# A change to a kernel

A Trainium2 kernel in raw Bass. Each change is traced through the code before it is run; then its result is given, and at the end why.

## The inputs

From the reference program:

~~~python
D_MODEL = 1024
BATCH = 1
SEQ = 512
DEPTH = 1
SSM_WIDTH = 512
SSM_GROUP = 16
SSM_GROUPS = SSM_WIDTH // SSM_GROUP
SSM_STATE = 64
DT_MIN = 1e-3
DT_MAX = 1e-1
N_HEADS = 8
HEAD_DIM = 64
ATTN_WIDTH = N_HEADS * HEAD_DIM
IDX_HEADS = 8
IDX_DIM = 64
TOPK_MAX = 256
Q_BLOCK = 128
N_EXPERTS = 64
TOP_K = 8
N_GROUPS = 8
TOPK_GROUPS = 4
EXPERT_DIM = 256
SHARED_DIM = 256
ROUTED_SCALE = 2.5
DISPATCH_BLOCK = 128
EPS = 1e-6
IN_SPLIT_SIZES = (SSM_WIDTH, ATTN_WIDTH, HEAD_DIM, HEAD_DIM, IDX_HEADS * IDX_DIM, IDX_DIM, IDX_HEADS, D_MODEL, D_MODEL)
IN_WIDTH = SSM_WIDTH + ATTN_WIDTH + 2 * HEAD_DIM + IDX_HEADS * IDX_DIM + IDX_DIM + IDX_HEADS + 2 * D_MODEL
kernel_name = "hybrid_s5_dsa_moe_adaln_block"
~~~

The reference program's inputs, by name, type and shape:

~~~text
x: float32 [1, 512, 1024]
c: float32 [1, 1024]
w_ada: float32 [1, 1024, 6144]
b_ada: float32 [1, 6144]
norm1_g: float32 [1, 1024]
w_in: float32 [1, 1024, 3784]
ssm_lambda_re: float32 [1, 32, 64]
ssm_lambda_im: float32 [1, 32, 64]
ssm_log_dt: float32 [1, 32]
ssm_b_re: float32 [1, 32, 64, 16]
ssm_b_im: float32 [1, 32, 64, 16]
ssm_c_re: float32 [1, 32, 16, 64]
ssm_c_im: float32 [1, 32, 16, 64]
ssm_d: float32 [1, 512]
ssm_w_glu: float32 [1, 512, 512]
ssm_b_glu: float32 [1, 512]
w_proj_ssm: float32 [1, 512, 1024]
w_proj_attn: float32 [1, 512, 1024]
w_out: float32 [1, 1024, 1024]
norm2_g: float32 [1, 1024]
w_router: float32 [1, 1024, 64]
router_bias: float32 [1, 64]
w_exp_gate: float32 [1, 64, 1024, 256]
w_exp_up: float32 [1, 64, 1024, 256]
w_exp_down: float32 [1, 64, 256, 1024]
w_sh_gate: float32 [1, 1024, 256]
w_sh_up: float32 [1, 1024, 256]
w_sh_down: float32 [1, 256, 1024]
norm_f_g: float32 [1024]
~~~

## The kernel

This version passes the check below. Parts that the changes do not touch are left out, as marked.

~~~python
import math
from contextlib import ExitStack
import concourse.bass as bass
from concourse import mybir
F32 = mybir.dt.float32
I32 = mybir.dt.int32
BF16 = mybir.dt.bfloat16
ALU = mybir.AluOpType
ACT = mybir.ActivationFunctionType
AX = mybir.AxisListType
P = 128
SEQ, DM = 512, 1024
TT, KD = SEQ // P, DM // P
G, GH, NS = 32, 16, 64
# ... lines 15 to 17 left out
NQ, QG = 4, G // 4
NH, HD = 8, 64
TOPK = min(256, SEQ // 4)
NE, EK, NGR, TG, ED = 64, 8, 8, 4, 256
EPG = NE // NGR
EPS = 1e-6
ROUTED_SCALE = 2.5
MASKED, TAKEN, LIM = -1.0e30, -3.0e38, -2.0e38
MAGIC = 12582912.0
TWO_PI = 2 * math.pi
C1 = 6.28125
# ... lines 29 to 35 stand in the diff
MAXOV = SEQ * EK // (P + 1)
XB = SEQ // P - 1
HALF = P // 2
HEAVY, WIDE = 4, 32
ORDER_OF_PASSES = "DFFDFFDHFFDFFDFFDHFFDFFDFFDHFFDFFDFFDHFFDFFDFF"
def passes_in_order():
    heavy, full, light = list(range(HEAVY)), list(range(HEAVY, WIDE)), list(range(WIDE, NE))
    loads, passes = [], []
    for kind in ORDER_OF_PASSES:
# ... lines 45 to 48 left out
        elif kind == "H":
# ... lines 50 to 56 left out
    assert sorted(loads) == list(range(NE))
# ... lines 58 to 61 left out
LOAD_OF = {j: n for n, j in enumerate(LOADS)}
FIRST_PASS, LAST_PASS = {}, {}
for _p, _units in enumerate(PASSES):
# ... lines 65 to 67 left out
O_SSM, O_Q, O_K, O_V, O_QI, O_KI, O_WI, O_GS, O_GA = 0, 512, 1024, 1088, 1152, 1664, 1728, 1736, 2760
FILL = {(0, 1): ("ga", 0), (0, 5): ("ga", 1), (1, 1): ("ga", 2), (1, 5): ("ga", 3),
        (2, 2): ("gs", 4), (2, 5): ("gs", 5), (3, 0): ("gs", 6), (3, 3): ("gs", 7)}
def groups_in_order():
# ... lines 72 to 75 left out
    o = [("lam", 0)] + [("uT", t, n) for t in range(TT) for n in range(2)] + [("mod", 0)]
    o += [("ssm", t) for t in range(TT)] + [("cT", j) for j in range(4)]
# ... lines 78 to 83 left out
    for i in range(TT):
        o += [("lg", i, 0), ("lg", i, 1)]
        for h in range(NH):
# ... lines 87 to 89 left out
            if (i, h) in FILL:
                o.append(FILL[i, h])
            if i and h == 1:
                o.append(("yaT", i - 1))
    o += [("glu", m) for m in range(4)] + [("yaT", TT - 1)] + [("ada", n) for n in range(4, 12)]
    o += [(n, d) for d in range(4) for n in ("ps", "pa")]
    o += [("ga", d) for d in range(4, 8)]
    o += [(n, d) for d in range(4, 8) for n in ("ps", "pa")]
# ... lines 98 to 103 left out
BY_VECTOR = {"cT", "K", "mod", "ada", "v1", "v2", "lg", "ps", "pa", "out", "cn", "ids", "gP", "pos", "cnt", "dn"}
ORDER = {g: n for n, g in enumerate(groups_in_order())}
# ... lines 106 to 110 left out
def stream_items():
    o = [("A", n) for n in range(4)] + [("ssm", 0), ("misc", 0), ("A", 4), ("qi", 0), ("gs", 0), ("A", 5)]
# ... lines 113 to 116 left out
ITEMS = {g: n for n, g in enumerate(stream_items())}
LAST_USE = {("ssm", 0): ("ssm", 3), ("misc", 0): ("vwT", 0), ("qi", 0): ("qiT", 3), ("q", 0): ("qT", 3),
# ... lines 119 to 121 left out
def a3(ap, n):
    return ap.rearrange("p (a b) -> p a b", a=n)
def build(nc, a, out):
    U2D = nc.dram_tensor("u2_rows", (SEQ, DM), F32, kind="Internal").ap()
    YD = nc.dram_tensor("expert_rows", (SEQ * EK, DM), F32, kind="Internal").ap()
    OVD = nc.dram_tensor("more_blocks", (MAXOV + 1, 4), I32, kind="Internal").ap()
    UD = nc.dram_tensor("u_ssm_rows", (SEQ, SW), F32, kind="Internal").ap()
    ctx = ExitStack()
    with ctx:
        def sb(name, shape, dt=F32):
            return ctx.enter_context(nc.sbuf_tensor(name, shape, dt))
# ... lines 133 to 135 left out
        H = sb("H", [P, TT, DM])
        ADA = sb("ADA", [P, 6 * DM])
        uTs = sb("uTs", [P, KD * SEQ])
        uT = a3(uTs[:, :], KD)
        XT = sb("XT", [P, TT * DM])
        qT, qiT = a3(XT[:, 0:2048], 4), a3(XT[:, 2048:4096], 4)
        unat = a3(XT[:, 2048:4096], 4)
        yT, y2T = qiT, qT
        UB = sb("UB", [P, 4096])
# ... lines 145 to 150 stand in the diff
        kiT = sb("kiT", [P, SEQ])
        vw = sb("vw", [P, TT, 72])
        GB = sb("GB", [P, DM])
        ident = sb("ident", [P, P])
        ones = sb("ones", [P, P])
# ... lines 156 to 158 left out
        csil, c_in = sm[:, 0:8], sm[:, 8:16]
# ... lines 160 to 162 left out
        shT, scT, g1T = sm[:, 252:260], sm[:, 260:268], sm[:, 268:276]
# ... lines 164 to 200 left out
        yaT = a3(work[:, 4352:6400], 4)
        sab = a3(work[:, 6400:8448], 4)
        tmpv = work[:, 8448:8960]
        sgb2 = a3(work[:, 8960:11008], 4)
        tmp2 = ADA[:, 0:512]
# ... lines 206 to 213 stand in the diff
                x_zero slot_hot list_done list_out x_tr x_out_s x_out_v gu_done g_silu h_ok hT_done hT_out expert_done
                y_out_s y_out_v ov_list ov_out ov_row ov_go ov_hot ov_ldone ov_idx ov_x ov_xt ov_xs ov_xv ov_gu
                ov_silu ov_h ov_ht ov_hts ov_y ov_yo ov_add all_added fin_add fin_sq final out_done""".split():
            S[n] = ctx.enter_context(nc.semaphore(n))
# ... lines 218 to 224 stand in the diff
        dn_in = [ctx.enter_context(nc.semaphore(f"expert_down_in{s}")) for s in range(RING)]
        def bank(g):
            return ps[ORDER[g] % NB]
        def done(eng, g):
            eng.wait_ge(S["group_done"], ORDER[g] + 1)
            return bank(g)
# ... lines 231 to 239 left out
        def arrived(eng, g):
            n = ITEMS[g]
            eng.wait_ge(s_in[n % 3], in_value[g])
            return strm[n % 3]
        def unused(eng, g):
            if g[0] == "A":
                eng.wait_ge(S["ada_sum"], g[1] + 1)
            else:
                done(eng, LAST_USE[g])
        def bc(ap, n, axis):
            shape = list(ap.shape)
            return ap.unsqueeze(axis).broadcast_to(shape[:axis] + [n] + shape[axis:])
        win_k = a["w_in"][0].rearrange("(k p) n -> p k n", p=P)
        wada_k = a["w_ada"][0].rearrange("(p k) n -> p k n", k=KD)
# ... lines 254 to 257 left out
        wgu = [ring[:, 6144 * s:6144 * s + 4096].rearrange("p (j k n) -> p k j n", j=2, k=KD) for s in slot_of]
        xg = [XT[:, 1024 * n:1024 * (n + 1)] for n in range(2)]
        xgT = [a3(XT[:, 2048 + 1024 * n:3072 + 1024 * n], KD) for n in range(2)]
# ... lines 261 to 293 left out
        gT = ADA[0:NE, 1024:1536]
# ... lines 295 to 302 left out
        HALF_ROW = EK * DM // 2
        y_part = [ring[:, HALF_ROW * n:HALF_ROW * (n + 1)] for n in range(6)] + [XT[:, :], uTs[:, :]]
        block = ctx.enter_context(nc.Block())
# ... lines 306 to 318 left out
        def _(sp):
            def load(g):
# ... lines 321 to 324 left out
                if k == "A":
                    part, j = g[1] // 4, g[1] % 4
                    sp.dma_start(a3(slot, 2), wada_k[:, 2 * j:2 * j + 2, 2048 * part:2048 * (part + 1)]).then_inc(s, 16)
                elif k in ("ssm", "qi", "q", "gs", "ga"):
                    c0 = {"ssm": O_SSM, "qi": O_QI, "q": O_Q, "gs": O_GS, "ga": O_GA}[k] + 512 * g[1]
                    sp.dma_start(a3(slot, 8), win_k[:, :, c0:c0 + 512]).then_inc(s, 16)
                elif k == "misc":
                    v = a3(slot[:, 0:8 * 200], 8)
                    for c, c0, w in ((0, O_KI, 64), (64, O_K, 128), (192, O_WI, 8)):
                        sp.dma_start(v[:, :, c:c + w], win_k[:, :, c0:c0 + w]).then_inc(s, 16)
                elif k == "glu":
                    sp.dma_start(a3(slot[:, 0:2048], 4), rows(a["ssm_w_glu"][0])).then_inc(s, 16)
                elif k == "pp":
                    for j, w in enumerate(("w_proj_ssm", "w_proj_attn")):
                        sp.dma_start(a3(slot[:, 2048 * j:2048 * (j + 1)], 4),
                                     rows(a[w][0])[:, :, 512 * g[1]:512 * (g[1] + 1)]).then_inc(s, 16)
                elif k == "out":
                    sp.dma_start(a3(slot, 8), rows(a["w_out"][0])[:, :, 512 * g[1]:512 * (g[1] + 1)]).then_inc(s, 16)
                elif k == "sh":
                    for j, w in enumerate(("w_sh_gate", "w_sh_up")):
# ... lines 345 to 348 left out
            def state_tables():
                for dst, pair in ((B1, ("ssm_b_re", "ssm_b_im")), (B2, ("ssm_b_im", "ssm_b_re"))):
                    for half, w in enumerate(pair):
                        sp.dma_start(a3(dst, G)[64 * half:64 * half + 64], a[w][0].rearrange("g p h -> p g h")).then_inc(S["bt_in"], 16)
                for j in range(4):
                    for n, pair in enumerate((("ssm_c_re", "ssm_c_im"), ("ssm_c_im", "ssm_c_re"))):
                        for half, w in enumerate(pair):
                            sp.dma_start(cn[:, 2 * j + n, 64 * half:64 * half + 64],
                                         a[w][0, 8 * j:8 * j + 8].rearrange("g h p -> (g h) p")).then_inc(S["ct_in"], 16)
                with nc.allow_non_contiguous_dma(reason="1024 values in all"):
# ... lines 359 to 373 stand in the diff
                        sp.dma_start(UB[0:NC, 512 * (7 - s):512 * (8 - s)],
                                     UD.rearrange("(c s) n -> c s n", s=CH)[:, s, :]).then_inc(S["u_chunks"], 16)
                load(g)
            def weights(w, e):
                return a[w][0][bass.ds(e, 1)].rearrange("e k n -> (e k) n").rearrange("(p k) n -> p (k n)", p=P)
# ... lines 379 to 385 left out
            sp.wait_ge(S["mixed"], KD)
# ... lines 387 to 392 left out
            done(sp, ("out", TT - 1, 1))
            load_gate_up(2, e2)
            done(sp, ("rt", 0))
            load_down(3, e3)
            done(sp, ("sh", 3))
            load_down(2, e2)
            sp.dma_start(wg[3], weights("w_exp_gate", e3)).then_inc(gu_in[3], 16)
            done(sp, ("dn", TT - 1, 1))
# ... lines 401 to 438 left out
            for t in range(TT):
                sp.wait_ge(S["final"], t + 1)
                sp.dma_start(out[0, P * t:P * (t + 1), :], H[:, t, :]).then_inc(S["out_done"], 16)
            sp.wait_ge(S["out_done"], 16 * TT)
        @block.gpsimd
        def _(pool):
            n_o = [0]
            E = nc.gpsimd
            def link(ins):
                n_o[0] += 1
                ins.then_inc(S["pool_o"], 1)
                pool.wait_ge(S["pool_o"], n_o[0])
            link(E.memset(ones[:], 1.0))
            E.affine_select(out=sg, in_=ones[:, 0:1], compare_op=ALU.is_gt, fill=-1.0, base=64, pattern=[[0, 1]], channel_multiplier=-1)
            E.affine_select(out=nsg, in_=ones[:, 0:1], compare_op=ALU.is_ge, fill=-1.0, base=-64, pattern=[[0, 1]], channel_multiplier=1)
            E.memset(W3, 0.0).then_inc(S["zeros"], 1)
# ... lines 455 to 461 left out
            E.affine_select(out=ident[:], in_=ident[:], compare_op=ALU.not_equal, fill=1.0, base=0,
                            pattern=[[-1, P]], channel_multiplier=1).then_inc(S["consts"], 1)
            pool.wait_ge(S["consts"], 1)
            E.memset(GC, 0.0)
            E.memset(GS, 0.0).then_inc(S["scan_zero"], 1)
            lr, li = lam[:, 0:32], lam[:, 32:64]
            taken(pool, ("lam", 0))
            pool.wait_ge(S["dt_exp"], 1)
# ... lines 470 to 479 left out
            sin_cos_args(E, link, A9, N9, AimS, Are).then_inc(S["angles"], 1)
            pool.wait_ge(S["sines"], 1)
# ... lines 482 to 502 left out
            pool.wait_ge(S["bt_in"], 64)
# ... lines 504 to 509 left out
            E.tensor_tensor(Zb, Zb, T512, ALU.subtract).then_inc(S["b_ok"], 1)
            pool.wait_ge(S["b_ok"], 1)
# ... lines 512 to 523 left out
            def s5_tables(q):
# ... lines 525 to 533 left out
                E.tensor_tensor(BA, BA, CA[:, 0:1024], ALU.add).then_inc(S["ba_ok"], 1)
                pool.wait_ge(S["ba_ok"], q + 1)
# ... lines 536 to 543 left out
                last.then_inc(S["ca_ok"], 1)
                pool.wait_ge(S["ca_ok"], q + 1)
# ... lines 546 to 553 left out
                last.then_inc(S["w2_ok"], 1)
                pool.wait_ge(S["w2_ok"], q + 1)
# ... lines 556 to 576 left out
            pool.dma_start(rbias, a["router_bias"][0:1, :].broadcast_to((P, NE))).then_inc(S["bias_in"], 16)
# ... lines 578 to 589 left out
            def gather(par, col, s):
                pool.sem_inc(S["pool_turn"], 1)
                E.indirect_dma_start(xg[par], None, U2D, bass.IndirectOffsetOnAxis(idx[:, col:col + 1], 0),
                                     bounds_check=SEQ - 1, oob_is_err=False).then_inc(s, 16)
            def scatter(y, col, s):
                pool.sem_inc(S["pool_turn"], 1)
# ... lines 596 to 644 left out
        def _(act):
            A = nc.scalar.activation
            n_o = [0]
            def link(ins):
                n_o[0] += 1
                ins.then_inc(S["scalar_o"], 1)
                act.wait_ge(S["scalar_o"], n_o[0])
            for j, w in enumerate(("ssm_lambda_re", "ssm_lambda_im")):
                for half in range(2):
                    act.dma_start(lamn[:, P * j + 64 * half:P * j + 64 * half + 64], a[w][0]).then_inc(S["lam_in"], 16)
            act.dma_start(dtb, a["ssm_log_dt"][0:1, :].broadcast_to((P, G))).then_inc(S["dt_in"], 16)
            with nc.allow_non_contiguous_dma(reason="1024 values"):
                act.dma_start(g1T, a["norm1_g"][0].rearrange("(k p) -> p k", p=P)).then_inc(S["g1_in"], 16)
            act.wait_ge(S["c_in"], 16)
            A(csil, c_in, ACT.Silu).then_inc(S["c_silu"], 1)
            act.wait_ge(S["dt_in"], 16)
            A(dtb, dtb, ACT.Exp).then_inc(S["dt_exp"], 1)
            takes(A(lam, done(act, ("lam", 0))[:, 0:64], ACT.Copy), ("lam", 0))
            act.wait_ge(S["x_in"], 16)
            for t in range(TT):
                link(A(UB[:, DM:2 * DM], H[:, t, :], ACT.Square, accum_out=ssq[:, t:t + 1]))
            A(junk1, ssq[:, 3:4], ACT.Copy).then_inc(S["squares"], 1)
            def root(c, count):
                act.wait_ge(S["inverse"], count)
                A(rstd[:, c], rstd[:, c], ACT.Sqrt).then_inc(S["root"], 1)
# ... lines 670 to 674 left out
            act.wait_ge(S["rstd_ok"], 1)
            for t in range(TT):
                A(ut4[:, t], H[:, t], ACT.Copy, scale=rstd[:, t:t + 1]).then_inc(S["u_tile"], 1)
# ... lines 678 to 680 left out
            act.wait_ge(S["angles"], 1)
            A(E9, E9, ACT.Exp)
            A(AimS, AimS, ACT.Sin)
            A(Are, Are, ACT.Sin).then_inc(S["sines"], 1)
# ... lines 685 to 687 left out
            def phases(q):
                act.wait_ge(S["phase_args"], q + 1)
                A(SIN, SIN, ACT.Sin)
                A(COS, COS, ACT.Sin).then_inc(S["phases"], 1)
            def arrange_u(q):
                if q == 0:
                    act.wait_ge(S["u_chunks"], 16 * CH)
                c0 = GH * QG * q
                src = UB[0:NC, :].rearrange("c (s n) -> c s n", s=CH)[:, :, c0:c0 + GH * QG]
                A(uperm.rearrange("c (g s h) -> c s g h", g=QG, s=CH), src.rearrange("c s (g h) -> c s g h", g=QG),
                  ACT.Copy).then_inc(S["u_perm"], 1)
            def s5_apply(q):
# ... lines 700 to 703 left out
                if q == 0:
                    act.wait_ge(S["zeros"], 1)
                for j in range(CH):
                    s = CH - 1 - j
                    act.dma_start(a3(W3, QG)[GH * j:GH * (j + 1), :, GH * s:P],
                                  a3(K16, QG)[:, :, 0:GH * (CH - s)]).then_inc(S["toeplitz"], 16)
# ... lines 710 to 724 left out
            act.wait_ge(S["modulation"], 1)
            taken(act, ("uT", TT - 1, 1))
            for k in range(1, KD, 2):
                A(uT[:, k], uT[:, k], ACT.Identity, scale=scT[:, k:k + 1], bias=shT[:, k:k + 1]).then_inc(S["u_ok_s"], 1)
# ... lines 729 to 784 left out
            act.wait_ge(S["bglu_in"], 16)
# ... lines 786 to 788 left out
            A(sgb2, sgb2, ACT.Sigmoid).then_inc(S["gates_ok"], 1)
            for m in range(4):
                b = done(act, ("glu", m))
# ... lines 792 to 799 left out
            act.dma_start(GB[:], a["norm2_g"][0:1, :].broadcast_to((P, DM))).then_inc(S["norm_in"], 16)
            for t in range(TT + 2):
                if t < TT:
                    act.wait_ge(S["h_out"], 2 * t + 2)
                    A(ADA[:, DM:2 * DM], H[:, t, :], ACT.Square, accum_out=ssq[:, t:t + 1]).then_inc(S["squares"], 1)
                    root(slice(t, t + 1), 2 + t)
                if t >= 2:
                    for n in range(2):
                        out_copy(("u2T", t - 2, n), uT[:, 4 * n:4 * n + 4, P * (t - 2):P * (t - 1)], view=lambda b: a3(b[:, :], 4))
            b = done(act, ("rt", 0))
# ... lines 810 to 816 left out
            act.dma_start(GB[:], a["norm_f_g"].rearrange("(a d) -> a d", a=1).broadcast_to((P, DM))).then_inc(S["norm_in"], 16)
            def copy_x(par, tr, count, s):
                act.wait_ge(tr, count)
                A(xgT[par][:, 0:4], a3(ps[1][:, :], 4), ACT.Copy).then_inc(s, 1)
            def silu(gu, count, s):
                act.wait_ge(gu, count)
                A(hg, ps[0][:, 0:ED], ACT.Silu).then_inc(s, 1)
            def result(p):
                act.wait_ge(S["expert_done"], p + 1)
                added(act, p - 2)
                A(ye[p % 2][:, 512:1024], ps[7][:, :], ACT.Copy, scale=gat[:, p % RING:p % RING + 1]).then_inc(S["y_out_s"], 1)
# ... lines 828 to 839 left out
            with act.Fori(0, 4) as ja:
                with act.If(n_ov > ja * OVG):
                    with act.Fori(0, OVG // 2) as jb:
                        jj = ja * (OVG // 2) + jb
                        for u in range(2):
                            j = jj * 2 + u
                            with act.If(n_ov > j):
# ... lines 847 to 850 left out
                                A(ye[u][:, 512:1024], ps[7][:, :], ACT.Copy, scale=gat[:, OC + u:OC + u + 1]).then_inc(S["ov_yo"], 1)
            for t in range(TT):
                act.wait_ge(S["fin_add"], t + 1)
                A(ut4[:, t], H[:, t, :], ACT.Square, accum_out=ssq[:, t:t + 1]).then_inc(S["fin_sq"], 1)
                root(slice(t, t + 1), 6 + t)
        @block.vector
        def _(dve):
            V = nc.vector
            n_o = [0]
            def link(ins):
                n_o[0] += 1
                ins.then_inc(S["vector_o"], 1)
                dve.wait_ge(S["vector_o"], n_o[0])
            def signal(ins, s, count):
                ins.then_inc(S[s], 1)
                dve.wait_ge(S[s], count)
# ... lines 867 to 884 stand in the diff
                link(V.tensor_scalar(var[:, c], ssq[:, c], 1.0 / DM, EPS, ALU.mult, ALU.add))
                V.reciprocal(rstd[:, c], var[:, c]).then_inc(S["inverse"], 1)
                dve.wait_ge(S["root"], count)
                link(V.tensor_tensor(newt[:, c], rstd[:, c], rstd[:, c], ALU.mult))
# ... lines 889 to 905 stand in the diff
                V.tensor_scalar(uT[:, k], uT[:, k], scT[:, k:k + 1], shT[:, k:k + 1], ALU.mult, ALU.add).then_inc(S["u_ok_v"], 1)
            def s5_kernel(q):
                if q:
                    dve.wait_ge(S["toeplitz"], 16 * CH * q)
                dve.wait_ge(S["dsk_in"], 16)
                link(V.tensor_tensor(a3(kd, QG), bc(ident[0:GH, 0:GH], QG, 1), bc(dsk[:, QG * q:QG * (q + 1)], GH, 2), ALU.mult))
                for n in range(2):
                    b = a3(done(dve, ("K", q, n))[0:GH, :], 4)
# ... lines 914 to 916 left out
            def s5_scan(q):
                dve.wait_ge(S["phases"], q + 1)
# ... lines 919 to 921 left out
                b = done(dve, ("v1", q))
                takes(V.tensor_tensor(Vt, b[:], COS, ALU.mult), ("v1", q))
                b = done(dve, ("v2", q))
# ... lines 925 to 931 left out
            def s5_phases(q):
                dve.wait_ge(S["b_ok"], 1)
                link(V.tensor_tensor(a3(D0, QG), bc(iota[:, 0:NC], QG, 1), bc(th[:, QG * q:QG * (q + 1)], NC, 2), ALU.mult))
                reduce_angle(V, link, D0, SIN, COS)
                signal(sin_cos_args(V, link, D0, GV, SIN, COS), "phase_args", q + 1)
            def index_scores(i):
                w = P * (i + 1)
                for h in range(NH):
# ... lines 940 to 946 left out
                    signal(ins, "relu_free", n + 1)
# ... lines 948 to 950 left out
                for _ in range(r0, r1):
                    link(V.max(top8, sc_of[i]))
                    link(V.match_replace(sc_of[i], top8, sc_of[i], TAKEN))
            dve.wait_ge(S["consts"], 1)
            for j in range(4):
# ... lines 956 to 968 stand in the diff
            s5_scan(0)
            s5_phases(1)
            s5_kernel(1)
            index_scores(3)
# ... lines 973 to 979 stand in the diff
            s5_kernel(3)
# ... lines 981 to 987 stand in the diff
                dve.wait_ge(S["prob"], NH * (i + 1))
                link(V.reciprocal(rinv[:, hd], rsum[:, hd]))
                dve.wait_ge(S["av_done"], NH * (i + 1))
                if i:
                    done(dve, ("yaT", i - 1))
                V.tensor_tensor(a3(yat, NH), a3(ps[6 + i % 2][:, :], NH), bc(rinv[:, hd], HD, 2), ALU.mult).then_inc(S["y_att"], 1)
            for i in range(TT):
# ... lines 995 to 999 left out
                for h in range(NH):
# ... lines 1001 to 1003 left out
                    if n >= 3:
                        done(dve, ("pT", (n - 3) // NH, (n - 3) % NH))
                    b = done(dve, ("lg", i, h))
                    t = tb[n % 3][:, 0:w]
                    out(V.scalar_tensor_tensor(t, b[:, 0:w], 2.0 ** (h + 1) * HD ** -0.5, Mb[i], ALU.mult, ALU.add), ("lg", i, h))
                    link(V.reduce_max(mx[:, n:n + 1], t, axis=AX.X))
# ... lines 1010 to 1028 stand in the diff
                taken(dve, ("ga", d))
                b = done(dve, ("ps", d))
                takes(V.tensor_tensor(mixT[:, d], b[:], (sgb, sgb2)[d // 4][:, d % 4], ALU.mult), ("ps", d))
                b = done(dve, ("pa", d))
                out(V.tensor_tensor(tmpv, b[:], sab[:, d % 4], ALU.mult), ("pa", d))
                signal(V.tensor_tensor(mixT[:, d], mixT[:, d], tmpv, ALU.add), "mixed", d + 1)
            dve.wait_ge(S["norm_in"], 16)
            link(V.scalar_tensor_tensor(ADA[:, 4 * DM:5 * DM], ADA[:, 4 * DM:5 * DM], 1.0, GB[:], ALU.add, ALU.mult))
            for t in range(TT):
                for n in range(2):
                    b = done(dve, ("out", t, n))
                    hh = H[:, t, 512 * n:512 * (n + 1)]
                    out(V.tensor_tensor(tmp2, b[:], ADA[:, 2 * DM + 512 * n:2 * DM + 512 * (n + 1)], ALU.mult), ("out", t, n))
                    signal(V.tensor_tensor(hh, hh, tmp2, ALU.add), "h_out", 2 * t + n + 1)
                dve.wait_ge(S["squares"], 2 + t)
                rms_scale(slice(t, t + 1), 2 + t)
                link(V.scalar_tensor_tensor(u2t4[:, t], H[:, t], rstd[:, t:t + 1], ADA[:, 4 * DM:5 * DM], ALU.mult, ALU.mult))
                signal(V.tensor_tensor(u2t4[:, t], u2t4[:, t], ADA[:, 3 * DM:4 * DM], ALU.add), "u2_tile", t + 1)
            dve.wait_ge(S["bias_in"], 16)
# ... lines 1048 to 1050 left out
            b4 = bia.rearrange("p t (g k) -> p t g k", g=NGR)
            for t in range(TT):
                for g in range(NGR):
                    ins = V.max(m2[:, t, g], b4[:, t, g])
# ... lines 1055 to 1063 left out
            link(V.tensor_tensor(wk.rearrange("p t (g k) -> p t g k", g=NGR), b4, bc(gm, EPG, 3), ALU.add))
# ... lines 1065 to 1067 left out
            signal(V.tensor_scalar(Mm, wk, LIM, None, ALU.is_lt), "chosen", 1)
# ... lines 1069 to 1075 left out
            b = done(dve, ("cn", 0))
# ... lines 1077 to 1082 left out
            def shared_hidden(m):
                b = done(dve, ("sh", 2 + m))
# ... lines 1085 to 1088 left out
            b = done(dve, ("ids", 0))
# ... lines 1090 to 1093 left out
            g = a3(done(dve, ("gP", 0))[:, 0:TT * NE], TT)
            signal(V.tensor_scalar(Mm, g, -0.5, None, ALU.is_gt), "slots", 1)
            out(V.tensor_scalar(r1, g, 0.0, None, ALU.max), ("gP", 0))
            V.tensor_tensor_scan(scr[:, 512:768], scr[:, 256:512], scr[:, 768:1024], 0.0, ALU.mult, ALU.add).then_inc(S["place_ok"], 1)
# ... lines 1098 to 1102 left out
            dve.wait_ge(S["place_ok"], 1)
# ... lines 1104 to 1130 left out
            def take_list(col, to, s, count, L=ps[5]):
# ... lines 1132 to 1136 left out
                V.scalar_tensor_tensor(idx[:, col:col + 1], L[:, 0:1], float(P), r, ALU.mult, ALU.add).then_inc(s[1], 1)
# ... lines 1138 to 1140 left out
            def copy_x(par, tr, count, s):
                dve.wait_ge(tr, count)
                V.tensor_copy(xgT[par][:, 4:8], a3(ps[2][:, :], 4)).then_inc(s, 1)
            def hidden(si, count, s):
                dve.wait_ge(si, count)
                V.tensor_tensor(hs, hg, ps[0][:, ED:2 * ED], ALU.mult).then_inc(s, 1)
            def hidden_t(ht, count, s):
                dve.wait_ge(ht, count)
                V.tensor_copy(hTe, a3(ps[3][:, 0:2 * P], 2)).then_inc(s, 1)
# ... lines 1150 to 1201 left out
            take_list(OC, None, (S["ov_em"], S["ov_idx"]), 1)
            result(NP - 1)
            copy_x(0, S["ov_xt"], 1, S["ov_xv"])
            with dve.Fori(0, 4) as ja:
                with dve.If(n_ov > ja * OVG):
                    with dve.Fori(0, OVG // 2) as jb:
                        jj = ja * (OVG // 2) + jb
                        for u in range(2):
                            j = jj * 2 + u
                            with dve.If(n_ov > j):
# ... lines 1212 to 1214 left out
                                take_list(OC + 1 - u, None, (S["ov_em"], S["ov_idx"]), j + 2)
# ... lines 1216 to 1221 left out
                                V.tensor_scalar(ye[u][:, 0:512], ps[6][:, :], gat[:, OC + u:OC + u + 1], None, ALU.mult).then_inc(S["ov_yo"], 1)
            dve.wait_ge(S["norm_in"], 32)
            for t in range(TT + 1):
                if t < TT:
                    dve.wait_ge(rows_in[2 * t + 1], 16)
                    y = y_part[2 * t + 1]
                    link(V.tensor_tensor(y[:, 0:2 * DM], y[:, 0:2 * DM], y[:, 2 * DM:4 * DM], ALU.add))
                    x = y[:, 0:DM]
                    link(V.tensor_tensor(x, x, y[:, DM:2 * DM], ALU.add))
                    dve.wait_ge(S["sums_ok"], t + 1)
                    for n in range(2):
                        c = slice(512 * n, 512 * (n + 1))
                        ins = V.tensor_tensor(x[:, c], x[:, c], ps[2 * (t % 2) + n][:, :], ALU.add)
                    signal(ins, "sums_taken", t + 1)
                    link(V.tensor_tensor(x, x, ADA[:, 5 * DM:6 * DM], ALU.mult))
                    signal(V.tensor_tensor(H[:, t], H[:, t], x, ALU.add), "fin_add", t + 1)
                if t:
                    c = slice(t - 1, t)
                    dve.wait_ge(S["fin_sq"], t)
                    rms_scale(c, 5 + t)
                    V.scalar_tensor_tensor(H[:, t - 1], H[:, t - 1], rstd[:, c], GB[:], ALU.mult, ALU.mult).then_inc(S["final"], 1)
        @block.tensor
        def _(pe):
            mm = nc.tensor.matmul
            def tr(o, i):
                k = i.shape[0]
                return nc.tensor.transpose(o, i, ident[0:k, 0:k])
            def begin(g):
                n = ORDER[g]
                assert n == begun[0], (g, n, begun[0])
                begun[0] += 1
                if n >= NB:
                    taken(pe, AT[n - NB])
                return bank(g)
            def end(ins):
                ins.then_inc(S["group_done"], 1)
            begun = [0]
            def product(g, chunks, rows_=P, cols=512):
                b = begin(g)
                for k, (l, r) in enumerate(chunks):
                    ins = mm(b[0:rows_, 0:cols], l, r, start=(k == 0), stop=(k == len(chunks) - 1))
                return ins
            pe.wait_ge(S["consts"], 1)
            pe.wait_ge(S["lam_in"], 64)
# ... lines 1266 to 1274 stand in the diff
                    for k in range(4):
                        ins = tr(b[:, P * k:P * (k + 1)], src[:, t, P * (4 * n + k):P * (4 * n + k + 1)])
                    end(ins)
            def projection_t(name, n, w, c0):
                ins = product((name, n), [(w[:, k, c0:c0 + P], uT[:, k]) for k in range(KD)])
                end(ins)
            def s5_build(q):
                pe.wait_ge(S["ba_ok"], q + 1)
                for n in range(2):
                    b = begin(("bT", q, n))
                    for g in range(4):
                        ins = tr(b[:, P * g:P * (g + 1)], BA[:, P * (4 * n + g):P * (4 * n + g + 1)])
                    end(ins)
                pe.wait_ge(S["ca_ok"], q + 1)
                for n in range(2):
                    b = begin(("K", q, n))
                    for g in range(4):
                        gg = 4 * n + g
                        CA = CAb[q % 2]
                        ins = mm(b[0:GH, P * g:P * (g + 1)], Xb[:, GH * (QG * q + gg):GH * (QG * q + gg + 1)],
                                 CA[:, 144 * gg:144 * gg + P], start=True, stop=True)
                    end(ins)
            def s5_apply(q):
                pe.wait_ge(S["u_perm"], q + 1)
                b = begin(("uc", q))
# ... lines 1300 to 1305 stand in the diff
                for g in range(QG):
                    ins = mm(b[:, NC * g:NC * (g + 1)], W1[:, P * g:P * (g + 1)], uc[:, NC * g:NC * (g + 1)], start=True, stop=True)
                end(ins)
                b = begin(("v2", q))
                for g in range(QG):
                    for half in range(2):
                        o = 64 * half
                        ins = mm(b[o:o + 64, NC * g:NC * (g + 1)], W1[:, P * g + 64 - o:P * g + P - o], uc[:, NC * g:NC * (g + 1)],
                                 start=True, stop=True)
                end(ins)
                projection_t("gs", q, a3(arrived(pe, ("gs", 0)), 8), P * q)
                pe.wait_ge(S["rotated"], q + 1)
                pe.wait_ge(S["w2_ok"], q + 1)
                pe.wait_ge(S["toeplitz"], 16 * CH * (q + 1))
                CA = CAb[q % 2]
                for n in range(2):
                    b = begin(("y", q, n))
                    for g in range(4):
                        gg = 4 * n + g
                        c, o = slice(NC * gg, NC * (gg + 1)), b[0:NC, P * g:P * (g + 1)]
                        mm(o, GC[:, c], CA[:, 144 * gg + GH:144 * (gg + 1)], start=True, stop=False)
                        mm(o, GS[:, c], W2[:, P * gg:P * (gg + 1)], start=False, stop=False)
                        ins = mm(o, uc[:, c], W3[:, P * gg:P * (gg + 1)], start=False, stop=True)
                    end(ins)
            def indexer(i):
                for h in range(NH):
# ... lines 1332 to 1350 stand in the diff
                tr(b[:, 0:P], cn[:, 2 * j])
                end(tr(b[:, P:2 * P], cn[:, 2 * j + 1]))
            w = a3(arrived(pe, ("misc", 0))[:, 0:8 * 200], 8)
            projection_t("kkT", 0, w, 0)
            end(product(("vwT", 0), [(w[:, k, P:P + 72], uT[:, k]) for k in range(KD)], rows_=72))
            taken(pe, ("vwT", 0))
            b = begin(("vw", 0))
            for t in range(TT):
                ins = tr(b[:, 72 * t:72 * (t + 1)], vwT[:, P * t:P * (t + 1)])
            end(ins)
            w = a3(arrived(pe, ("qi", 0)), 8)
            for m in range(4):
                projection_t("qiT", m, w, P * m)
            taken(pe, ("qiT", 3))
            def gates(name, half):
# ... lines 1366 to 1371 stand in the diff
            s5_apply(0)
            s5_build(1)
            indexer(3)
            s5_apply(1)
            s5_build(2)
            s5_apply(2)
            s5_build(3)
            s5_apply(3)
            w = a3(arrived(pe, ("q", 0)), 8)
            for m in range(4):
                projection_t("qT", m, w, P * m)
            taken(pe, ("y", NQ - 1, 1))
            yv = UB[0:NC, :].rearrange("c (t n) -> c t n", t=CH)
            for m in range(4):
                b = begin(("yT", m))
                for t in range(CH):
                    ins = tr(b[:, NC * t:NC * (t + 1)], yv[:, t, P * m:P * (m + 1)])
                end(ins)
            taken(pe, ("qT", 3))
            def turn_y(i):
                pe.wait_ge(S["y_att"], i + 1)
                b = begin(("yaT", i))
                for m in range(4):
                    ins = tr(b[:, P * m:P * (m + 1)], yat[:, P * m:P * (m + 1)])
                end(ins)
            for i in range(TT):
                w_ = P * (i + 1)
                def logits(h):
                    o = 64 * (h % 2)
                    end(product(("lg", i, h), [(qT[o:o + 64, h // 2, P * i:P * (i + 1)], kT[o:o + 64, 0:w_])], cols=w_))
                def values(h):
                    taken(pe, ("pT", i, h))
                    n = NH * i + h
                    for s in range(i + 1):
                        ins = mm(ps[6 + i % 2][:, HD * h:HD * (h + 1)], pTb[n % 2][:, P * s:P * (s + 1)], vw[:, s, 0:HD],
# ... lines 1407 to 1412 left out
                for h in range(NH):
# ... lines 1414 to 1416 left out
                    pe.wait_ge(S["prob"], n + 1)
                    b = begin(("pT", i, h))
                    for s in range(i + 1):
                        ins = tr(b[:, P * s:P * (s + 1)], tb[n % 3][:, P * s:P * (s + 1)])
                    end(ins)
# ... lines 1422 to 1427 stand in the diff
                        values(h - 1)
                values(NH - 1)
            taken(pe, ("yT", 3))
            w = a3(arrived(pe, ("glu", 0))[:, 0:2048], 4)
            for m in range(4):
                end(product(("glu", m), [(w[:, k, P * m:P * (m + 1)], yT[:, k]) for k in range(4)]))
            turn_y(TT - 1)
            def branches(half):
                wp = arrived(pe, ("pp", half))
                for d in range(4 * half, 4 * half + 4):
                    for name, y, o in (("ps", y2T, 0), ("pa", yaT, 2048)):
                        w = a3(wp[:, o:o + 2048], 4)
                        end(product((name, d), [(w[:, k, P * (d % 4):P * (d % 4 + 1)], y[:, k]) for k in range(4)]))
            for n in range(4, 12):
                ada(n)
# ... lines 1443 to 1447 left out
            pe.wait_ge(S["mixed"], KD)
            w = [a3(arrived(pe, ("out", n)), 8) for n in range(2)]
            for t in range(TT + 2):
                if t < TT:
                    for n in range(2):
                        end(product(("out", t, n), [(mixT[:, k, P * t:P * (t + 1)], w[n][:, k]) for k in range(KD)]))
# ... lines 1454 to 1457 left out
            wd = arrived(pe, ("shd", 0))
            wr = a3(wd[:, 2048:2560], 8)
            end(product(("rt", 0), [(wr[:, k], uT[:, k]) for k in range(KD)], rows_=NE))
            taken(pe, ("rt", 0))
            b = begin(("rtT", 0))
            for t in range(TT):
                ins = tr(b[:, NE * t:NE * (t + 1)], scT64[:, P * t:P * (t + 1)])
            end(ins)
            w = a3(arrived(pe, ("sh", 0)), 8)
# ... lines 1467 to 1469 left out
            b = begin(("cn", 0))
            for t in range(TT):
                mm(b[:, 0:NE], ones[:], Mm[:, t], start=(t == 0), stop=(t == TT - 1))
            for t in range(TT):
                ins = mm(b[0:NE, NE:NE + 1], Mm[:, t], ones[:, 0:1], start=(t == 0), stop=(t == TT - 1))
            end(ins)
            projection_t("sh", 2, w, P * 2)
            pe.wait_ge(S["ranked"], 1)
            end(product(("ids", 0), [(eid, perm)], cols=NE))
            pe.wait_ge(S["weighed"], 1)
            b = begin(("gT", 0))
            for t in range(TT):
                ins = tr(b[0:NE, P * t:P * (t + 1)], r2[:, t])
            end(ins)
            projection_t("sh", 3, w, P * 3)
            taken(pe, ("gT", 0))
            b = begin(("gP", 0))
            for t in range(TT):
                ins = mm(b[:, NE * t:NE * (t + 1)], gT[:, P * t:P * (t + 1)], perm, start=True, stop=True)
            end(ins)
            pe.wait_ge(S["slots"], 1)
            b = begin(("pos", 0))
            for t in range(TT):
                for s in range(t + 1):
                    ins = mm(b[:, NE * t:NE * (t + 1)], (ones if s < t else lower)[:], Mm[:, s], start=(s == 0), stop=(s == t))
            end(ins)
            end(product(("cnt", 0), [(ones[:], Mm[:, s]) for s in range(TT)], cols=NE))
            def make_list(par, rhs, s, L=ps[5]):
                for t in range(TT):
                    ins = mm(L[:, 0:RC], hot[par][:, t], rhs(t), start=(t == 0), stop=(t == TT - 1))
                ins.then_inc(s, 1)
            def turn_x(par, s):
                for k in range(KD):
                    ins = tr(ps[1 + k // 4][:, P * (k % 4):P * (k % 4 + 1)], xg[par].rearrange("s (p k) -> s k p", k=KD)[:, k])
# ... lines 1504 to 1617 left out
            for t in range(TT):
                if t >= 2:
                    pe.wait_ge(S["sums_taken"], t - 1)
# ... lines 1621 to 1625 left out
                ins.then_inc(S["sums_ok"], 1)
# ... lines 1627 to 1644 left out
~~~

## The check

Each version is built for the chip and then run in the instruction-level simulator with its race detector on. The run must end, and the outputs must be finite and agree with the reference within bounds. A version can fail by a data race, a semaphore race, a deadlock, NaN or inf, wrong values, a read of memory that it has not written, or a refusal by the build. The simulator fills memory that was never written with NaN and refuses most reads of bytes that still belong to an earlier tile.

## Change 1, to the kernel above

~~~diff
--- before.py
+++ after.py
@@ -29,7 +29,7 @@
 C2 = 1.9350051879882812e-03
 C3 = TWO_PI - C1 - C2
 SIN_MAX = 3.1415925
-NB = 6
+NB = 5
 RING = 4
 NEP = NE + RING
 RC = 6
@@ -145,6 +145,7 @@
         ut4 = a3(UB[:, :], TT)
         mixT = a3(UB[:, :], KD)
         vwT = ADA[0:72, 0:512]
+        ada_rows = [ADA[:, 2048:2560], ADA[:, 4096:4608], ADA[:, 4608:5120]]
         scT64 = ADA[0:NE, 1024:1536]
         u2t4 = a3(XT[:, :], TT)
         kT = sb("kT", [P, SEQ])
@@ -206,8 +207,8 @@
         sgb = a3(ADA[:, 0:2048], 4)
         ps = [ctx.enter_context(nc.psum_tensor(f"ps{b}", [P, 512], F32)) for b in range(8)]
         S = {}
-        for n in """x_in c_in b_in norm_in lam_in ct_in bt_in dt_in dsk_in bglu_in bias_in consts ada_zero
-                c_silu dt_exp angles sines squares u_tile ada_sum pool_turn u_perm inverse root empties ov_em b_ok ba_ok ca_ok w2_ok phase_args phases zeros place_ok sums_ok sums_taken scan_zero g1_in rstd_ok modulation u_ok_v u_ok_s gates_ok toeplitz
+        for n in """x_in c_in b_in norm_in lam_in ct_in bt_in dt_in dsk_in bglu_in bias_in consts
+                c_silu dt_exp angles sines squares u_tile ada_sum ada_row pool_turn u_perm inverse root empties ov_em b_ok ba_ok ca_ok w2_ok phase_args phases zeros place_ok sums_ok sums_taken scan_zero g1_in rstd_ok modulation u_ok_v u_ok_s gates_ok toeplitz
                 u_rows u_chunks rotated relu_free causal dist t_max prob av_done y_att y2_ok mixed h_out
                 u2_tile u2_rows masks chosen ranked weighed ids_ok slots shared hbase heads
                 group_done out_scalar out_vector vector_o scalar_o pool_o
@@ -218,7 +219,7 @@
         y_added = [ctx.enter_context(nc.semaphore(f"y_added{n}")) for n in range(2)]
         ov_w = [ctx.enter_context(nc.semaphore(f"ov_weights{n}")) for n in range(2)]
         gathered = [ctx.enter_context(nc.semaphore(f"gathered{n}")) for n in range(2)]
-        b_in = [ctx.enter_context(nc.semaphore(f"b_in{n}")) for n in range(2)]
+        b_in = [ctx.enter_context(nc.semaphore(f"b_in{n}")) for n in range(3)]
         rows_in = [ctx.enter_context(nc.semaphore(f"rows_in{n}")) for n in range(2 * TT)]
         s_in = [ctx.enter_context(nc.semaphore(f"stream_in{s}")) for s in range(3)]
         gu_in = [ctx.enter_context(nc.semaphore(f"expert_gate_up_in{s}")) for s in range(RING)]
@@ -359,15 +360,20 @@
                     sp.dma_start(dsk, a["ssm_d"][0].rearrange("(g h) -> h g", h=GH)).then_inc(S["dsk_in"], 16)
                     sp.dma_start(bglu, a["ssm_b_glu"][0].rearrange("(m p) -> p m", p=P)).then_inc(S["bglu_in"], 16)
             sp.dma_start(c_in, a["c"][0].rearrange("(p k) -> p k", k=KD)).then_inc(S["c_in"], 16)
+            sp.dma_start(H[:], a["x"][0].rearrange("(t p) d -> p t d", p=P)).then_inc(S["x_in"], 16)
+            def bias_of_part(part):
+                for q in range(4):
+                    c0 = 2048 * part + 512 * q
+                    sp.dma_start(ada_rows[part][32 * q:32 * (q + 1), :], a["b_ada"][0:1, c0:c0 + 512].broadcast_to((32, 512)))\
+                        .then_inc(b_in[part], 16)
             load(("A", 0))
-            sp.dma_start(H[:], a["x"][0].rearrange("(t p) d -> p t d", p=P)).then_inc(S["x_in"], 16)
             load(("A", 1))
-            for n, c in enumerate((slice(0, 2 * DM), slice(2 * DM, 6 * DM))):
-                sp.wait_ge(S["ada_zero"], n + 1)
-                sp.dma_start(ADA[0:1, c], a["b_ada"][0:1, c]).then_inc(b_in[n], 16)
+            bias_of_part(0)
             for g in list(ITEMS)[2:]:
                 if g == ("misc", 0):
                     state_tables()
+                    bias_of_part(1)
+                    bias_of_part(2)
                 if g == ("A", 5):
                     sp.wait_ge(S["u_rows"], 16 * TT)
                     for s in range(CH):
@@ -867,18 +873,10 @@
             def out(ins, g):
                 takes(ins, g)
                 taken(dve, g)
-            V.memset(ADA[:, 0:2 * DM], 0.0).then_inc(S["ada_zero"], 1)
-            V.memset(ADA[:, 2 * DM:6 * DM], 0.0).then_inc(S["ada_zero"], 1)
-            dve.wait_ge(b_in[0], 16)
-            dve.wait_ge(S["c_silu"], 1)
-            def ada_half(n, k):
-                part, j = n // 4, n % 4
-                acc = ADA[:, 2048 * part:2048 * (part + 1)]
-                return V.scalar_tensor_tensor(acc, a3(arrived(dve, ("A", n)), 2)[:, k], csil[:, 2 * j + k:2 * j + k + 1], acc,
-                                              ALU.mult, ALU.add)
-            def ada_piece(n):
-                link(ada_half(n, 0))
-                signal(ada_half(n, 1), "ada_sum", n + 1)
+            def ada_row(part):
+                dve.wait_ge(b_in[part], 64)
+                dve.wait_ge(S["ada_sum"], 4 * (part + 1))
+                V.tensor_tensor(ada_rows[part], ada_rows[part], ps[5][:, :], ALU.add).then_inc(S["ada_row"], 1)
             def ada_out(n):
                 out(V.tensor_copy(ADA[:, 512 * n:512 * (n + 1)], done(dve, ("ada", n))[:]), ("ada", n))
             def rms_scale(c, count):
@@ -889,17 +887,15 @@
                 link(V.tensor_tensor(newt[:, c], newt[:, c], var[:, c], ALU.mult))
                 link(V.tensor_scalar(newt[:, c], newt[:, c], -0.5, 1.5, ALU.mult, ALU.add))
                 link(V.tensor_tensor(rstd[:, c], rstd[:, c], newt[:, c], ALU.mult))
-            for n in range(2):
-                ada_piece(n)
             dve.wait_ge(S["squares"], 1)
             rms_scale(slice(0, TT), 1)
             V.tensor_copy(junk1, rstd[:, 0:1]).then_inc(S["rstd_ok"], 1)
-            for n in range(2, 4):
-                ada_piece(n)
+            ada_row(0)
             dve.wait_ge(S["g1_in"], 16)
             b = done(dve, ("mod", 0))
-            V.tensor_copy(shT, b[:, 0:KD])
-            out(V.scalar_tensor_tensor(scT, b[:, KD:2 * KD], 1.0, g1T, ALU.add, ALU.mult), ("mod", 0))
+            b4 = b[:, :].rearrange("p (c q r) -> p q r c", c=4, q=4)[:, :, 0]
+            V.tensor_copy(a3(shT, 2), b4[:, 0:2])
+            out(V.scalar_tensor_tensor(a3(scT, 2), b4[:, 2:4], 1.0, a3(g1T, 2), ALU.add, ALU.mult), ("mod", 0))
             V.tensor_copy(junk1, scT[:, 0:1]).then_inc(S["modulation"], 1)
             taken(dve, ("uT", TT - 1, 1))
             for k in range(0, KD, 2):
@@ -956,13 +952,10 @@
                 b = done(dve, ("cT", j))
                 V.tensor_scalar(X[:, P * j:P * (j + 1)], b[:, 0:P], sg, None, ALU.mult)
                 takes(V.tensor_scalar(Z[:, P * j:P * (j + 1)], b[:, P:2 * P], nsg, None, ALU.mult), ("cT", j))
-            dve.wait_ge(b_in[1], 16)
             dve.wait_ge(S["scan_zero"], 1)
-            ada_piece(4)
             taken(dve, ("vw", 0))
             link(V.tensor_scalar(wis, vw[:, :, HD:HD + NH], float(NH * 64) ** -0.5, None, ALU.mult))
             s5_phases(0)
-            ada_piece(5)
             index_scores(1)
             s5_kernel(0)
             index_scores(2)
@@ -973,7 +966,6 @@
             s5_scan(1)
             s5_phases(2)
             s5_kernel(2)
-            ada_piece(6)
             s5_scan(2)
             s5_phases(3)
             top_k(1, 0, 4)
@@ -981,7 +973,7 @@
             top_k(1, 4, 10)
             s5_scan(3)
             top_k(1, 10, 16)
-            ada_piece(7)
+            ada_row(1)
             top_k(2, 0, 16)
             def attended(i):
                 hd = slice(NH * i, NH * (i + 1))
@@ -1010,19 +1002,16 @@
                     V.tensor_scalar(nb[:, n:n + 1], mx[:, n:n + 1], -(2.0 ** -(h + 1)), None, ALU.mult).then_inc(S["t_max"], 1)
                     if i and h == 1:
                         attended(i - 1)
-                    if (i, h - 2) in FILL:
-                        k = list(FILL).index((i, h - 2))
-                        if k % 2 == 0:
-                            link(ada_half(8 + k // 2, 0))
-                        else:
-                            signal(ada_half(8 + k // 2, 1), "ada_sum", 9 + k // 2)
             attended(TT - 1)
             for m in range(4):
                 taken(dve, ("glu", m))
                 done(dve, ("glu", 3))
                 V.tensor_tensor(y2T[:, m, :].rearrange("p (c t) -> p t c", t=CH), a3(yT[:, m, :], CH), a3(tb[m % 2], CH),
                                 ALU.mult).then_inc(S["y2_ok"], 1)
+            ada_row(2)
             for n in range(4, 12):
+                if n == 9:
+                    done(dve, ("ada", 11))
                 ada_out(n)
             dve.wait_ge(S["gates_ok"], 1)
             for d in range(KD):
@@ -1266,9 +1255,23 @@
             b = begin(("lam", 0))
             tr(b[:, 0:32], lamn[:, 0:P])
             end(tr(b[:, 32:64], lamn[:, P:2 * P]))
+            def ada_piece(n):
+                part, j = n // 4, n % 4
+                w = a3(arrived(pe, ("A", n)), 2)
+                if n == 0:
+                    pe.wait_ge(S["c_silu"], 1)
+                elif j == 0:
+                    pe.wait_ge(S["ada_row"], part)
+                for k in range(2):
+                    col = csil[:, 2 * j + k:2 * j + k + 1].broadcast_to((P, 32))
+                    for q in range(4):
+                        ins = mm(ps[5][32 * q:32 * (q + 1), :], col, w[:, k, 512 * q:512 * (q + 1)],
+                                 start=(j == 0 and k == 0), stop=(j == 3 and k == 1))
+                ins.then_inc(S["ada_sum"], 1)
             def ada(n):
-                pe.wait_ge(S["ada_sum"], 4 * (n // 4 + 1))
-                end(product(("ada", n), [(ones[:], ADA[:, 512 * n:512 * (n + 1)])]))
+                pe.wait_ge(S["ada_row"], n // 4 + 1)
+                row = ident[:, 32 * (n % 4):32 * (n % 4) + 1].broadcast_to((P, P))
+                end(product(("ada", n), [(row, ada_rows[n // 4])]))
             def transposed_rows(name, t, src):
                 for n in range(2):
                     b = begin((name, t, n))
@@ -1300,6 +1303,8 @@
                 for g in range(QG):
                     ins = tr(b[:, NC * g:NC * (g + 1)], uperm[:, P * g:P * (g + 1)])
                 end(ins)
+                if q < 3:
+                    ada_piece(5 + q)
                 taken(pe, ("bT", q, 1))
                 taken(pe, ("uc", q))
                 b = begin(("v1", q))
@@ -1332,19 +1337,26 @@
                     o = 64 * (h % 2)
                     end(product(("idx", i, h), [(qiT[o:o + 64, h // 2, P * i:P * (i + 1)], kiT[o:o + 64, 0:P * (i + 1)])],
                                 cols=P * (i + 1)))
+            ada_piece(0)
+            ada_piece(1)
             for t in range(TT):
                 pe.wait_ge(S["u_tile"], t + 1)
                 transposed_rows("uT", t, ut4)
-            pe.wait_ge(S["ada_sum"], 4)
+            ada_piece(2)
+            ada_piece(3)
+            pe.wait_ge(S["ada_row"], 1)
             b = begin(("mod", 0))
-            for c in range(2 * KD):
-                ins = mm(b[:, c:c + 1], ADA[:, P * c:P * (c + 1)], ones[:, 0:1], start=True, stop=True)
+            for c in range(4):
+                ins = tr(b[:, P * c:P * (c + 1)], ada_rows[0][:, P * c:P * (c + 1)])
             end(ins)
-            pe.wait_ge(S["u_ok_v"], KD // 2)
-            pe.wait_ge(S["u_ok_s"], KD // 2)
             w = a3(arrived(pe, ("ssm", 0)), 8)
             for t in range(TT):
-                end(product(("ssm", t), [(uT[:, k, P * t:P * (t + 1)], w[:, k]) for k in range(KD)]))
+                b = begin(("ssm", t))
+                for k in range(KD):
+                    if t == 0:
+                        pe.wait_ge(S["u_ok_s" if k % 2 else "u_ok_v"], k // 2 + 1)
+                    ins = mm(b[:, :], uT[:, k, P * t:P * (t + 1)], w[:, k], start=(k == 0), stop=(k == KD - 1))
+                end(ins)
             pe.wait_ge(S["ct_in"], 256)
             for j in range(4):
                 b = begin(("cT", j))
@@ -1366,6 +1378,7 @@
                 w = a3(arrived(pe, (name, half)), 8)
                 for d in range(4):
                     projection_t(name, 4 * half + d, w, P * d)
+            ada_piece(4)
             indexer(1)
             s5_build(0)
             indexer(2)
@@ -1422,6 +1435,8 @@
                     if (i, h) in FILL:
                         name, d = FILL[i, h]
                         projection_t(name, d, a3(arrived(pe, (name, d // 4)), 8), P * (d % 4))
+                        if list(FILL).index((i, h)) % 2:
+                            ada_piece(8 + list(FILL).index((i, h)) // 2)
                     if i and h == 1:
                         turn_y(i - 1)
                     if h:
~~~

### Trace

1. The diff, in order.
 - `NB` goes from 6 to 5. Ring groups use ps[0..4], and ps[5] leaves the ring.
 - `ada_rows` names three [128, 512] slices of ADA: 2048:2560, 4096:4608, 4608:5120.
 - Semaphore `ada_zero` is removed, `ada_row` is added, and `b_in` grows to three.
 - SP: the x load moves up. `bias_of_part` makes four DMAs per part. Parts 1 and 2 are issued before the load of `("misc", 0)`.
 - Vector: the memsets, `ada_half` and `ada_piece` go. `ada_row(part)` adds ps[5] to the bias rows. `mod` is read through a 4-dim view. `ada_out` gains a wait at n == 9.
 - Tensor: `ada_piece(n)` accumulates into ps[5]. `ada(n)` picks a row with an ident column. `mod` becomes four transposes. The `ssm` products wait per k.
 - Tensor: pieces 0 and 1 come before uT, 2 and 3 after it, 4 before `indexer(1)`, 5 to 7 inside `s5_apply(0..2)`, 8 to 11 at the odd FILL places.

2. Values of one piece. For n = 0, k = 0, the stationary operand is csil[:, 0:1] broadcast to (128, 32) and the moving operand is w[:, 0, 512q:512q+512]. The output is ps[5][32q:32q+32, 0:512], one full bank in one quadrant. Does `start` for q = 1 wipe q = 0? The Trainium skill's PSUM page says the clear covers the bank times the quadrants written, so only quadrant q. Pieces n = 0..3 use csil columns 0..7, matching wada_k rows 2j and 2j+1. Piece 3, k = 1 stops the sum. The arithmetic is right.

3. Bias and row. b_in[part] receives 4 × 16 = 64, and `dve.wait_ge(b_in[part], 64)` needs all of it. `ada_sum` at 4(part+1) puts the last matmul before the vector read. `pe.wait_ge(S["ada_row"], part)` holds piece 4 until row 0 is taken, and piece 8 until row 1 is taken. ps[5] is guarded in both directions. The vector add has one PSUM input, which is legal.

4. `mod`. A transpose puts value 512q + 128c + p at b[p, 128c + 32q + r]. The view `"p (c q r) -> p q r c"` at r = 0 gives [p, q, c]. With q = 0, 1, chunk k = 4q + c fills shT 0..7; q = 2, 3 gives scT. g1T has the same chunk order. Correct.

5. `ada(n)` and overwrites. For n = 6, ident column 64 selects row 64 of ada_rows[1], value 512·6 onward. Does `ada_out(4)` overwrite a row still in use? It writes 2048:2560, ada_rows[0], last read by `mod`. `ada_out(8)` writes 4096:4608, last read by `ada(7)`, which precedes `ada(8)`. `ada_out(9)` writes 4608:5120, and the new `done(dve, ("ada", 11))` covers its readers. That wait cannot block: with NB = 5, group ada 11 needs ada 6 taken, and `ada_out(6)` comes earlier.

6. First stream trips. `n % 3` gives the slots. The first printed items are A0 = 0, A1 = 1, A2 = 2, A3 = 3, ssm = 4, misc = 5, A4 = 6, qi = 7, gs = 8, A5 = 9. A3 reuses slot 0 after A0, whose release is `ada_sum` ≥ 1 from piece 0. The tensor queue runs that piece before uT. ssm follows A1 and misc follows A2. A4 in slot 0 needs piece 3, reached before `mod`. qi in slot 1 needs ssm group 3. gs in slot 2 needs vwT. All are reached in tensor order.

7. Middle trip. A5 is item 9, slot 0, and needs `ada_sum` ≥ 5 from piece 4, placed before `indexer(1)`. Its other printed condition is `u_rows`, which the tensor queue's ssm groups feed. So `ada_piece(5)` in `s5_apply(0)` can get its weights.

8. Last trip before attention: can A6 and A7 both arrive by `s5_apply(2)`? The order of items from 10 on is left out, but each index is at least 10, so one of the two has index 11 or more. Item 11 goes to slot 11 % 3 = 2, which holds gs, item 8. SP walks `for g in list(ITEMS)[2:]` in order, so nothing from item 11 on is loaded until gs is released.

9. When is gs released? `unused` calls `done(eng, LAST_USE[g])`. The entry for gs is left out, as is the wait inside `load`. The readers are printed: `projection_t("gs", q, a3(arrived(pe, ("gs", 0)), 8), P * q)` in `s5_apply(q)` for q = 0..3. The last read is group ("gs", 3) in `s5_apply(3)`. The version before the change passes the race detector with these readers, so the refill of slot 2 must be ordered after that group.

10. Running the tensor queue: `s5_apply(0)` has piece 5; `s5_apply(1)` has piece 6; `s5_apply(2)` reaches `if q < 3: ada_piece(5 + q)`, piece 7, before its own v1, v2 and gs products. `arrived(pe, ("A", 7))` waits on stream_in for A7. If A6 = 10, that load can run in slot 1 once qiT is done, but A7 is at least 11. SP waits for group ("gs", 3), which sits behind `ada_piece(7)` on the in-order tensor queue. Each waits for the other. If A6 itself is at 11 or later, the same cycle closes one call earlier.

11. Was this cycle in the old code? The removed vector `ada_piece(7)` stood after `s5_scan(3)` and `top_k(1, 10, 16)`. The tensor queue never waited for A7 inside `s5_apply`, so gs 3 could finish and release slot 2. The diff leaves `stream_items` and `LAST_USE` unchanged, so nothing printed moves A7 forward.

12. Remaining places. Per-k waits in ssm, t = 0: k = 0 needs `u_ok_v` ≥ 1 and k = 7 needs `u_ok_s` ≥ 4. The producers wait on `modulation` and uT, both earlier. Pieces 8 to 11 come after the stall. Hidden aliases of ADA cannot be judged.

13. Weighing: values, bias counts, ps[5] ordering and row overwrites close. The cycle between SP's refill of slot 2 and piece 7 in `s5_apply(2)` holds on every schedule, since both queues are in order. No fault met earlier was found. The forecast is a hang, with a small reserve for the left-out stream lines.

Verdict before the run: it deadlocks (chance of passing: 6 in 100).

### Result

The version deadlocked.

~~~text
DeadlockException: Deadlock detected!
simulate(): machine quiescent with 66 timeline(s) still parked — deadlock:
  core 0 I-119: parked on SemWait { wait: SyncWait { sync_type: semaphore, id: 168, ant_name: Some("group_done"), wait_mode: sem_ge_imm, wait_value: Some(87), wait_reg: None }, receive_overhead_ns: 0 }
  core 0 I-2520: parked on SemWait { wait: SyncWait { sync_type: semaphore, id: 169, ant_name: Some("out_scalar"), wait_mode: sem_ge_imm, wait_value: Some(62), wait_reg: None }, receive_overhead_ns: 35 }
  core 0 I-3531: parked on SemWait { wait: SyncWait { sync_type: semaphore, id: 168, ant_name: Some("group_done"), wait_mode: sem_ge_imm, wait_value: Some(77), wait_reg: None }, receive_overhead_ns: 8 }
[cut]
~~~

## Trying a fix

Step 10 of the trace found this cycle. Recounting, ("gs", 3) is ORDER 86, so SP's I-119 waits for 87; I-3531's 77 is ("gs", 2), order 76, which sits behind `ada_piece(7)`. Piece 7 must follow ("gs", 3), so it moves behind `s5_apply(3)`.

~~~diff
--- before.py
+++ after.py
@@ -1304,5 +1304,5 @@
                     ins = tr(b[:, NC * g:NC * (g + 1)], uperm[:, P * g:P * (g + 1)])
                 end(ins)
-                if q < 3:
+                if q < 2:
                     ada_piece(5 + q)
                 taken(pe, ("bT", q, 1))
@@ -1391,4 +1391,5 @@
             s5_build(3)
             s5_apply(3)
+            ada_piece(7)
             w = a3(arrived(pe, ("q", 0)), 8)
             for m in range(4):
~~~

After `s5_apply(3)` group ("gs", 3) is issued, so SP can refill slot 2 and go on to A7. Pieces stay in order, `ada_sum` still reaches 8 for `ada_row(1)`, and piece 8 still follows that row. The risk is the left-out stream order: q or A7 at item 14 could form another cycle. Attention pieces and hidden aliases of ADA have not been run yet, so a later fault remains possible. Chance of passing: 80 in 100.

The patched version passed the check.

The run ends and the outputs agree with the reference, so moving `ada_piece(7)` behind `s5_apply(3)` cures the cycle; no chip run was made. Both hunks ran only together. The patch gives up the place of piece 7 inside `s5_apply(2)`; the other pieces stay where the change put them. That I-119 is SP is an inference: the message names no queue. The remark about q or A7 at item 14 was a guess at left-out lines.

## Why change 1 failed

The deciding rule comes from the code: each queue runs in order, and SP refills a slot only after `LAST_USE`. A wait for a load may therefore not stand ahead of the group that releases a slot which SP must refill on the way to it. Before the change the vector queue consumed A7, after `s5_scan(3)`, so the tensor queue did not wait for it there. A chip would hang too, since the wait cannot be met; the Trainium skill's page on debugging hangs lists an unsatisfiable set of waits as a cause.

The trace in hindsight. The forecast before the first run was right. Steps 8 to 10 decided it, and they hold. Step 9 inferred the gs entry of `LAST_USE` from its readers, and step 8 bounded A7's index without the left-out stream order. Step 10 left open whether the stall comes one call earlier. The patched version keeps `ada_piece(6)` in `s5_apply(1)` and passes, so A6 is item 10. Whether item 11 is A7 or another load stays open. Chip behaviour: not run.

To carry over. When the consumer of a streamed buffer moves to another engine's in-order queue, compute the slot of each load up to that buffer, and check that the last reader of every slot that must be refilled on the way can run without the new wait being met. If that reader is on the same queue, it must stand before the new wait.
